# A change to a kernel

A Trainium2 kernel in raw Bass. Each change is traced through the code before it is run; then its result is given, and at the end why.

## The inputs

From the reference program:

~~~python
D_MODEL = 1024
BATCH = 1
SEQ = 1024
DEPTH = 1
GLA_HEADS = 4
GLA_V = D_MODEL // 2
GLA_DV = GLA_V // GLA_HEADS
GLA_DK = GLA_DV // 2
GLA_QK = GLA_HEADS * GLA_DK
GLA_GATE_RANK = 16
GLA_GATE_NORMALIZER = 16.0
HGRN_HEADS = 4
HGRN_V = D_MODEL - GLA_V
HGRN_DV = HGRN_V // HGRN_HEADS
HGRN_DK = 128
HGRN_K = HGRN_HEADS * HGRN_DK
MIX_WIDTH = GLA_V + HGRN_V
CHUNK = 64
D_FF = 4 * D_MODEL
N_MOD = 6
EPS = 1e-6
IN_SPLITS = (GLA_QK, GLA_QK, GLA_V, GLA_GATE_RANK, GLA_V,
             HGRN_K, HGRN_K, HGRN_V, HGRN_V)
IN_WIDTH = sum(IN_SPLITS)
IN_OFFSETS = [int(o) for o in np.cumsum(IN_SPLITS)[:-1]]
kernel_name = "hymba_style_gla_hgrn2_adaln_layer"
_drawn_inputs = setup_inputs
def setup_inputs(seed: int = 0) -> dict:
    key = jax.random.key(seed)
    ks = jax.random.split(key, 14)
    nrm = jax.random.normal
    f32 = jnp.float32
    return {
        "x": nrm(ks[0], (BATCH, SEQ, D_MODEL), f32),
        "c": nrm(ks[1], (BATCH, D_MODEL), f32),
        "w_ada": nrm(ks[2], (DEPTH, D_MODEL, N_MOD * D_MODEL), f32) * (D_MODEL ** -0.5),
        "b_ada": nrm(ks[3], (DEPTH, N_MOD * D_MODEL), f32) * 0.02,
        "w_in": nrm(ks[4], (DEPTH, D_MODEL, IN_WIDTH), f32) * (D_MODEL ** -0.5),
        "gla_gate_w2": nrm(ks[5], (DEPTH, GLA_GATE_RANK, GLA_QK), f32) * (GLA_GATE_RANK ** -0.5),
        "gla_gate_b2": nrm(ks[6], (DEPTH, GLA_QK), f32) * 0.02,
        "gla_norm_g": 1.0 + 0.02 * nrm(ks[7], (DEPTH, GLA_DV), f32),
        "hgrn_lb_logits": nrm(ks[8], (DEPTH + 1, HGRN_K), f32) * 0.1,
        "hgrn_norm_g": 1.0 + 0.02 * nrm(ks[9], (DEPTH, HGRN_DV), f32),
        "w_out": nrm(ks[10], (DEPTH, MIX_WIDTH, D_MODEL), f32) * (MIX_WIDTH ** -0.5),
        "w_mlp1": nrm(ks[11], (DEPTH, D_MODEL, D_FF), f32) * (D_MODEL ** -0.5),
        "w_mlp2": nrm(ks[12], (DEPTH, D_FF, D_MODEL), f32) * (D_FF ** -0.5),
        "final_norm_g": 1.0 + 0.02 * nrm(ks[13], (D_MODEL,), f32),
    }
def setup_inputs(seed=0):
    import zlib
    import numpy as np
    out = dict(_drawn_inputs(seed))
    spreads = {}
    factors = {'gla_gate_b2': 8.0,
     'gla_norm_g': 8.0,
     'hgrn_lb_logits': 8.0,
     'hgrn_norm_g': 8.0,
     'final_norm_g': 2.838}
    for name, (base, spread) in spreads.items():
        noise = np.random.default_rng([zlib.crc32(name.encode()), seed]).standard_normal(out[name].shape)
        drawn = base * np.exp(spread * noise) if base else spread * noise
        out[name] = __import__('jax').numpy.asarray(drawn.astype(out[name].dtype))
    for name, factor in factors.items():
        out[name] = (out[name] * factor).astype(out[name].dtype)
    return out
~~~

## The kernel

This version passes the check below. Parts that the changes do not touch are left out, as marked.

~~~python
from contextlib import ExitStack
import concourse.bass as bass
from concourse import mybir
F32 = mybir.dt.float32
F32R = mybir.dt.float32r
U8 = mybir.dt.uint8
U32 = mybir.dt.uint32
ACT = mybir.ActivationFunctionType
ALU = mybir.AluOpType
P = 128
D = 1024
T = 1024
KT = D // P
HALF = T // 2
CH = 64
NC = T // CH
TT = T // P
# ... lines 18 to 22 left out
U_OUT = 29
U_MLP = 37
U_END = 101
BLOCKS = DFF // D
R_ADA, R_C, R_LB, R_GG, R_GH, R_B2, ROWS = 0, 48, 56, 64, 65, 66, 68
def attention_steps(own, prev):
# ... lines 29 to 40 left out
    if prev == "H":
# ... lines 42 to 44 left out
        s[3] += [("o", 0, 0, 2)]
        s[4] += [("up", 2, 1, 3), ("up", 3, 1, 0), ("ss", 0, 0, 1)]
# ... lines 47 to 55 stand in the diff
    for step in s:
        for n, piece in enumerate(step):
# ... lines 58 to 60 left out
def before(kind, gi):
    if kind == "v":
        return (0, 2, 6)[gi] if isinstance(gi, int) and gi < 3 else 10 + 2 * (gi - 3)
    if kind == "k":
        return 0 if isinstance(gi, int) and gi < 1 else 2 * (gi - 1)
# ... lines 66 to 72 stand in the diff
        return (0, 0, 30)[gi] if isinstance(gi, int) and gi < 3 else 60 + 15 * (gi - 3)
    return (0, 0, 4)[gi] if isinstance(gi, int) and gi < 3 else 8 + 2 * (gi - 3)
def update_chunks(prev, q):
    per = 2 if prev == "P" else 4
    first = 2 * per * (q // 2) + q % 2
# ... lines 78 to 84 left out
def hybrid_layer(nc, x, c, w_ada, b_ada, w_in, gate_w2, gate_b2, gla_g, lb_logits, hgrn_g, w_out, w1, w2,
                 final_g, out):
    steps = {name: attention_steps(*kinds) for name, kinds in GROUPS.items()}
    with ExitStack() as ctx:
        sem = lambda name: ctx.enter_context(nc.semaphore(name))
        bank = lambda name: ctx.enter_context(nc.psum_tensor(name, [P, HALF], F32))
        def at(name, kb, shape, dt=F32):
            return nc.alloc_sbuf_tensor_at(name, shape, dt, offset=int((17 + kb) * 1024))
        xT = at("xT", 0, [P, KT, T])
        a_hi = at("a_hi", 32, [P, KT, T], F32R)
        a_lo = at("a_lo", 64, [P, KT, T], F32R)
        a_full = at("a_full", 64, [P, KT, T])
        h_hi = at("h_hi", 96, [P, KT, T], F32R)
        h_lo = at("h_lo", 128, [P, KT, T], F32R)
        h_full = at("h_full", 128, [P, KT, T])
        out_stage = at("out_stage", 96, [P, TT, D])
        mixed = at("mixed", 96, [P, 8, T])
        ada_slots = [at(f"ada_slot{i}", kb, [P, D]) for i, kb in enumerate((96, 100, 104, 108, 152, 156, 120))]
        ada_acc = at("ada_acc", 112, [P, 2 * D])
        glr = at("glr", 120, [RANK, T])
        cum = at("cum", 124, [P, T])
        rows = at("rows", 124, [ROWS, P])
# ... lines 107 to 110 left out
        x_stage = [at(f"x_stage{i}", 128 + 4 * i, [P, D]) for i in range(4)]
        v_nat = at("v_nat", 144, [P, 2, TT, P])
        masked = at("masked", 152, [P, 2, HALF])
        stat = at("stat", 156, [P, 2, HALF])
# ... lines 115 to 119 left out
        squares = at("squares", 184.5, [P, 4, HALF])
        k_nat = at("k_nat", 192.5, [P, 4, P])
        t0 = at("t0", 194.5, [P, T])
        t1 = at("t1", 198.5, [P, T])
        gain = at("gain", 194.5, [P, D])
        fin = at("fin", 198.5, [P, TT, 4])
        ones = at("ones", 202.5, [P, P])
        ident = at("ident", 203, [P, P])
# ... lines 128 to 130 left out
        mod = at("mod", 206, [P, 48])
        cols = at("cols", 206.1875, [P, ROWS])
        misc = at("misc", 206.46875, [P, 48])
        decay = at("decay", 206.6875, [P, NC])
        x_stat = at("x_stat", 206.6875, [P, TT])
# ... lines 136 to 138 left out
        eps, one = misc[:, 40:41], misc[:, 41:42]
        UB = [bank(f"unit_bank{i}") for i in range(4)]
        SB = [bank(f"small_bank{i}") for i in range(4)]
        rows_loaded, w2_loaded, gain_loaded = sem("rows_loaded"), sem("w2_loaded"), sem("gain_loaded")
        x_loaded = [sem(f"x_loaded{i}") for i in range(4)]
        ada_loaded = [sem(f"ada_loaded{i}") for i in range(7)]
# ... lines 145 to 161 stand in the diff
        forget_ready, hk_ready, q_silu = sem("forget_ready"), sem("hk_ready"), sem("q_silu")
        log_a, cum_ready, d_mid, d_last = sem("log_a"), sem("cum_ready"), sem("d_mid"), sem("d_last")
        e_q, e_k, e_end, e_cum = sem("e_q"), sem("e_k"), sem("e_end"), sem("e_cum")
        k_rel_ready, k_end_ready = sem("k_rel_ready"), sem("k_end_ready")
        q_rel_ready, q_cum_ready, decay_ready = sem("q_rel_ready"), sem("q_cum_ready"), sem("decay_ready")
        mask_zero = sem("mask_zero")
# ... lines 168 to 174 stand in the diff
        def row(t, k):
            return t[:, k] if isinstance(k, int) else t[:, bass.ds(k, 1)].rearrange("p a b -> p (a b)")
        def col(t, j):
            return t[:, j:j + 1] if isinstance(j, int) else t[:, bass.ds(j, 1)]
        def flat(t):
            return t.rearrange("p a b -> p (a b)")
# ... lines 181 to 188 left out
        def eight(e, pair, first=IN_TURN, last=IN_TURN):
# ... lines 190 to 193 left out
        def is_pair(i, i0):
            return isinstance(i, int) and i == i0
# ... lines 196 to 218 left out
        def _(sp):
            def load_x(t):
                if t >= 4:
                    sp.wait_ge(filled["x"], 2 * (t - 3))
                    sp.wait_ge(x_squared, t - 3)
                sp.dma_start(x_stage[t % 4][:, :], x[0, t * P:(t + 1) * P, :]).then_inc(x_loaded[t % 4], 16)
# ... lines 225 to 229 left out
            def load_ada(n):
                slot, added = ada_slot(n)
                if added:
                    sp.wait_ge(ada_added, added)
                if n == 32:
                    sp.wait_ge(filled["z"], 4)
                g, k, h = ada_piece(n)
                if g == 0:
                    src = w_ada[0, k * P:(k + 1) * P, 0:2 * D].rearrange("p (a n) -> p a n", a=2)
                    sp.dma_start(ada_slots[slot][:, :].rearrange("p (a n) -> p a n", a=2),
                                 src[:, :, h * (D // 2):(h + 1) * (D // 2)]).then_inc(ada_loaded[slot], 16)
                else:
                    sp.dma_start(ada_slots[slot][:, :], w_ada[0, k * P:(k + 1) * P, (2 * g + h) * D:(2 * g + h + 1) * D]
                                 ).then_inc(ada_loaded[slot], 16)
            for t in range(3):
                load_x(t)
            for src, r0, n in ((b_ada[0], R_ADA, 48), (c[0], R_C, 8), (lb_logits.rearrange("l n -> (l n)"), R_LB, 8),
# ... lines 247 to 260 stand in the diff
            pair_cols = [GQ, GV, GV + P, GK + P, GQ + P, GV + 2 * P, GV + 3 * P]
            head_cols = [HF, HQ, HI, GG]
# ... lines 263 to 279 left out
            with sp.Fori(0, BLOCKS) as b:
                with sp.Fori(0, KT // 2) as i:
                    for j in range(2):
                        load_unit(16 * b + 2 * i + U_MLP + j, (U_MLP + j) % 2, w1, 0, b * D + i * (2 * P) + j * P)
                with sp.Fori(0, KT // 2) as i:
                    for j in range(2):
# ... lines 286 to 295 stand in the diff
                pool.wait_ge(whi_ready, u + 1)
                pool.tensor_tensor(w_lo[slot][:, :, :], raw[slot][:, :, :], w_hi[slot][:, :, :].bitcast(F32),
                                   ALU.subtract).then_inc(wlo_ready, 1)
            pool.memset(ones[:, :], 1.0).then_inc(consts, 1)
            pool.memset(ident[:, :], 0.0).then_inc(consts, 1)
# ... lines 301 to 309 left out
            pool.memset(causal[0:CH, CH:P], 0.0).then_inc(consts, 1)
            pool.memset(state[:, 0, :], 0.0).then_inc(consts, 1)
# ... lines 312 to 318 stand in the diff
                    pool.tensor_tensor(tok(lo[:, k], half), tok(full[:, k], half), tok(hi[:, k], half).bitcast(F32),
# ... lines 320 to 331 stand in the diff
                low(u, u % 2)
            with pool.Fori(0, 4) as i:
                for j in range(4):
                    low(4 * i + 13 + j, (1 + j) % 2)
# ... lines 336 to 341 left out
            pool.memset(t1[:, :], 0.0).then_inc(sum2, 1)
# ... lines 343 to 361 left out
        def _(act):
            def high(u, slot, loads):
                act.wait_ge(raw_loaded[slot], 16 * loads)
                if not isinstance(u, int) or u >= 2:
                    act.wait_ge(unit_filled[1], u - 1)
                act.activation(w_hi[slot][:, :, :], raw[slot][:, :, :], ACT.Copy).then_inc(whi_ready, 1)
            def high_of(u):
# ... lines 369 to 411 stand in the diff
            high_of(2)
            def group(name, gi, h):
# ... lines 414 to 421 left out
                def finished(kind):
                    total = sum(p[0] == kind for x in s for p in x)
                    if total:
                        act.wait_ge(filled[kind], before(kind, gi) + total)
# ... lines 426 to 541 left out
            def high_of_pair(u, i, j):
                high(2 * i + u + j + 2, (u + j) % 2, i + ((u + j + 2) // 2 + 1))
# ... lines 544 to 568 stand in the diff
                    if behind:
                        m, half, n = behind.pop()
                        act.wait_ge(hid_sq, 16 * b + n + 1)
                        act.activation(tok(row(a_hi, m), half), tok(row(a_full, m), half), ACT.Copy
                                       ).then_inc(hid_hi, 1)
                def up_pair(i, order):
                    for idx, (j, half) in enumerate(order):
                        m = 2 * i + j
                        if is_pair(i, 0) and j == 0:
                            act.wait_ge(unit_read[half], 16 * b + U_MLP)
                        act.wait_ge(unit_filled[half], 16 * b + m + U_MLP + 1)
# ... lines 580 to 597 left out
            for t in range(TT + 1):
                if t < TT:
                    for j in range(2):
                        if t >= 2:
                            act.wait_ge(y_squared, 2 * t + j - 3)
                        act.wait_ge(filled["y"], 2 * t + j + 1)
                        act.activation(squares[:, 2 * (t % 2) + j, :], y_bank(t, j), ACT.Square, accum_out=fin[:, t, j:j + 1]
# ... lines 605 to 614 stand in the diff
                return pe.matmul(out_ap, left, right, start=start, stop=stop)
            def half_unit(u, j, half, hi, lo, ready=None, tiles=range(KT)):
                dst = UB[(2 * j + half) % 4]
                if tiles[0] == 0:
                    if not isinstance(u, int) or u >= 2:
                        pe.wait_ge(unit_read[half], u - 1)
                    pe.wait_ge(wlo_ready, u + 1)
                for k in tiles:
                    if ready:
                        ready(k, half)
                    wh, wl = w_hi[j % 2][:, k, :], w_lo[j % 2][:, k, :]
                    ah, al = tok(hi[:, k], half), tok(lo[:, k], half)
                    product(dst[:, :], wh, ah, k == 0, False)
                    product(dst[:, :], wh, al, False, False)
                    mm = product(dst[:, :], wl, ah, False, k == KT - 1)
                if tiles[-1] == KT - 1:
                    mm.then_inc(unit_filled[half], 1)
            def split_ready(use):
                def ready(k, half):
                    if use == 0:
                        n = 4 * (k // 4) + 2 * half + (k % 4) // 2 + 1
                    else:
                        n = 8 * use + 4 * half + k // 2 + 1
                    pe.wait_ge(lo_dve if k % 2 else lo_pool, n)
                return ready
            def turn(src, b):
# ... lines 641 to 658 stand in the diff
                    mm = product(SB[b][:, :], w2s[:, gi * P:(gi + 1) * P], tok(glr, half))
                elif kind == "v":
                    if which == 0:
# ... lines 662 to 664 left out
                    mm = turn([vT[which][:, t * P:(t + 1) * P] for t in range(4 * half, 4 * half + 4)], b)
                elif kind == "k":
                    pe.wait_ge(k_end_ready, gi)
                    mm = turn([k_end[:, t * P:(t + 1) * P] for t in range(4 * half, 4 * half + 4)], b)
                elif kind == "sc":
                    pe.wait_ge(k_rel_ready, gi)
                    pe.wait_ge(q_rel_ready, gi)
                    for i in range(4):
                        t = slice((4 * half + i) * P, (4 * half + i + 1) * P)
                        mm = product(SB[b][:, i * P:(i + 1) * P], k_rel[mine, t], q_rel[mine, t])
                elif kind == "up":
                    pe.wait_ge(read["k"], before("k", gi) + half + 1)
                    pe.wait_ge(read["v"], before("v", gi) + (half + 1 if prev == "P" else 0))
                    for place, n in enumerate(update_chunks(prev, which)):
                        r = slice(CH * (n % 2), CH * (n % 2) + CH)
                        dst = SB[b][:, place * P * width:(place + 1) * P * width]
                        mm = product(dst, k_nat[r, (n // 2) % 4, :], v_nat[r, 0:width, n // 2, :])
                elif kind == "o":
                    at_n = (2 * half + which) if prev == "P" else half
                    pe.wait_ge(read["sc"], before("sc", gi) + at_n + 1)
                    pe.wait_ge(read["up"], before("chunks", gi) + (8 * half + 7) * width)
                    pe.wait_ge(q_cum_ready, gi)
                    slot = which if prev == "P" else half
                    for i in range(4):
# ... lines 689 to 691 left out
                        for cc in range(2):
                            n = 2 * t + cc
                            mm = product(SB[b][:, i * P + cc * CH:i * P + cc * CH + CH], state[mine, n, :],
                                         q_cum[mine, n * CH:(n + 1) * CH], False, cc == 1)
                else:
                    pe.wait_ge(o_squared, before("o", gi) + n + 1)
# ... lines 698 to 706 stand in the diff
                        pe.wait_ge(read["x"], 2 * t + j - 1)
                    turn([x_stage[t % 4][:, (4 * j + i) * P:(4 * j + i + 1) * P] for i in range(4)], j
                         ).then_inc(filled["x"], 1)
# ... lines 710 to 724 stand in the diff
                for half in range(2):
                    half_unit(u, u, half, a_hi, a_lo, split_ready(0), range(4, KT))
            def group(name, gi, h):
# ... lines 728 to 735 left out
                for jj in range(8):
# ... lines 737 to 740 left out
                    if not (name == "P0" and j == 0):
                        half_unit(u0 + j, 1 + j, half, a_hi, a_lo)
                    for p in steps[name][jj]:
                        b = p[3]
# ... lines 745 to 751 stand in the diff
                                pe.wait_ge(read[kind], before("chunks" if kind == "up" else kind, gi))
# ... lines 753 to 776 stand in the diff
                    for idx, (j, half) in enumerate(order):
                        u = 16 * b + 2 * i + U_MLP + 8 + j
                        if last and is_pair(i, 3) and idx == 3:
                            turn_back(0)
# ... lines 781 to 787 stand in the diff
                eight(pe, up_pair, first=BY_HALVES)
                eight(pe, down_pair, last=BY_HALVES if last else IN_TURN)
            def turn_back(t):
                pe.wait_ge(unit_read[t // 4], U_END)
                if t == 2:
                    pe.wait_ge(unit_read[1], U_END - 1)
                for j in range(2):
                    if t >= 3:
                        pe.wait_ge(read["y"], 2 * (t - 3) + j + 1)
                    for i in range(4):
                        mm = pe.transpose(y_bank(t, j)[:, i * P:(i + 1) * P], xT[:, 4 * j + i, t * P:(t + 1) * P],
# ... lines 799 to 805 stand in the diff
            def split_low(n, full, hi, lo, half, k):
                dve.wait_ge(split_hi, n)
                dve.tensor_tensor(tok(lo[:, k], half), tok(full[:, k], half), tok(hi[:, k], half).bitcast(F32),
                                  ALU.subtract).then_inc(lo_dve, 1)
            def add_ada(n):
                g, k, h = ada_piece(n)
                wait_ada(dve, n)
# ... lines 813 to 844 stand in the diff
            l0, l1 = cols[:, R_LB:R_LB + 4], cols[:, R_LB + 4:R_LB + 8]
            then(dve.tensor_tensor(lb_m, l0, l1, ALU.max))
# ... lines 847 to 852 left out
            then(dve.tensor_tensor(lb_s, lb_e[:, 0:4], lb_e[:, 4:8], ALU.add))
            then(dve.reciprocal(lb_s, lb_s))
# ... lines 855 to 888 stand in the diff
            def group(name, gi, h):
                own, prev = GROUPS[name]
                s = steps[name]
                def finished(kind):
                    total = sum(p[0] == kind for x in s for p in x)
                    if total:
                        dve.wait_ge(filled[kind], before(kind, gi) + total)
                def read_out(slot):
# ... lines 897 to 903 stand in the diff
                        if kind == "z":
                            dve.wait_ge(z_abs, n + 1)
                            dve.tensor_scalar(tok(cum, half), SB[b][:, :], col(cols, R_B2 + gi), 0.0, ALU.add, ALU.min
                                              ).then_inc(read["z"], 1)
                        elif kind == "sc":
                            dve.wait_ge(filled["sc"], n + 1)
# ... lines 910 to 913 left out
                            dve.copy_predicated(masked[:, slot_, :].rearrange("p (a b) -> p a b", a=4),
                                                causal[:, :].bitcast(U32)[:, None, :].broadcast_to([P, 4, P]),
                                                SB[b][:, :].rearrange("p (a b) -> p a b", a=4)
                                                ).then_inc(read["sc"], 1)
                        elif kind == "up":
# ... lines 919 to 922 left out
                            done = before("chunks", gi)
# ... lines 924 to 1031 left out
            def residual(u, u_ring, gate_col, m, half, first):
                if first:
                    dve.wait_ge(unit_read[half], u)
                dve.wait_ge(unit_filled[half], u + 1)
                dst = tok(row(xT, m), half)
# ... lines 1037 to 1042 stand in the diff
                    if k < KT:
                        dve.tensor_tensor(tok(h_full[:, k], half), tok(xT[:, k], half), tok(t0, half), ALU.mult
                                          ).then_inc(normalised, 1)
                    if k >= 3 and k % 2:
                        split_low(32 + half * KT + k - 1, h_full, h_hi, h_lo, half, k - 2)
            def out_pair(i, order):
                for idx, (j, half) in enumerate(order):
# ... lines 1050 to 1056 stand in the diff
            def mlp_block(b, last):
                behind = []
                def low_hidden():
                    if behind:
                        m, half, n = behind.pop()
                        dve.wait_ge(hid_hi, 16 * b + n + 1)
                        dve.tensor_tensor(tok(row(a_lo, m), half), tok(row(a_full, m), half),
                                          tok(row(a_hi, m), half).bitcast(F32), ALU.subtract).then_inc(hid_lo, 1)
                def up_pair(i, order):
                    for idx, (j, half) in enumerate(order):
                        m = 2 * i + j
                        dve.wait_ge(unit_read[half], 16 * b + m + U_MLP + 1)
                        t = tok(row(a_full, m), half)
                        dve.tensor_tensor(t, t, t, ALU.mult).then_inc(hid_sq, 1)
# ... lines 1071 to 1082 left out
            def last_norm(tiles):
                for t in tiles:
                    if t < TT:
                        dve.wait_ge(y_squared, 2 * t + 2)
# ... lines 1087 to 1092 stand in the diff
                            cols_ = slice(j * HALF, (j + 1) * HALF)
                            dve.scalar_tensor_tensor(out_stage[:, t - 1, cols_], y_bank(t - 1, j), fin[:, t - 1, 3:4],
                                                     gain[:, cols_], ALU.mult, ALU.mult).then_inc(read["y"], 1)
# ... lines 1096 to 1117 left out
~~~

## The check

Each version is built for the chip and then run in the instruction-level simulator with its race detector on. The run must end, and the outputs must be finite and agree with the reference within bounds. A version can fail by a data race, a semaphore race, a deadlock, NaN or inf, wrong values, a read of memory that it has not written, or a refusal by the build. The simulator fills memory that was never written with NaN and refuses most reads of bytes that still belong to an earlier tile.

## Change 1, to the kernel above

~~~diff
--- before.py
+++ after.py
@@ -47,9 +47,11 @@
         s[5] += [("o", 0, 1, 2)]
         s[6] += [("ss", 0, 1, 3)]
     if own == "P" and prev is None:
-        s[6] += [("ada", 1, 0, 2)]
+        s[6] += [("ada", 1, 0, 2), ("ada", 1, 1, 3)]
+        s[7] += [("ada", 1, 2, 2), ("ada", 1, 3, 3)]
     if own == "H" and prev == "P":
-        s[5] += [("ada", 2, 0, 0)]
+        s[5] += [("ada", 2, 0, 0), ("ada", 2, 1, 1)]
+        s[6] += [("ada", 2, 2, 2), ("ada", 2, 3, 3)]
     if own in "PH":
         s[7] += [("v", 0, 0, 0), ("v", 0, 1, 1)]
     seen = {}
@@ -66,7 +68,7 @@
     if kind == "z":
         return 2 * gi
     if kind == "ada":
-        return (2, 3, 3)[gi] if isinstance(gi, int) and gi < 3 else 4
+        return (4, 8, 8)[gi] if isinstance(gi, int) and gi < 3 else 12
     if kind == "up":
         return (0, 0, 8)[gi] if isinstance(gi, int) and gi < 3 else 16 + 4 * (gi - 3)
     if kind == "chunks":
@@ -145,17 +147,17 @@
         raw_loaded = [sem(f"raw_loaded{i}") for i in range(2)]
         consts, setup = sem("consts"), sem("setup")
         cond_ready, lb_exp = sem("cond_ready"), sem("lb_exp")
-        x_squared, x_ln, x_rms, diag_ready = sem("x_squared"), sem("x_ln"), sem("x_rms"), sem("diag_ready")
+        x_squared, x_rms, x_inverse, diag_ready = sem("x_squared"), sem("x_rms"), sem("x_inverse"), sem("diag_ready")
         squares2, sum2, rms_ready = sem("squares2"), sem("sum2"), sem("rms_ready")
-        ada_added, scale_ready = sem("ada_added"), sem("scale_ready")
+        ada_added, ada_sum = sem("ada_added"), sem("ada_sum")
         normalised, modulated = sem("normalised"), sem("modulated")
-        modulated_late = sem("modulated_late")
+        scaled = sem("scaled")
         split_hi, lo_pool, lo_dve = sem("split_hi"), sem("lo_pool"), sem("lo_dve")
         whi_ready, wlo_ready = sem("whi_ready"), sem("wlo_ready")
         unit_filled = [sem(f"unit_filled{half}") for half in range(2)]
         unit_read = [sem(f"unit_read{half}") for half in range(2)]
         filled = {k: sem(f"{k}_filled") for k in ("rows", "x", "stat", "ada", "z", "v", "k", "sc", "up", "o", "ss", "y")}
-        read = {"rows": sem("cols_ready"), "x": sem("xT_ready"), "stat": sem("stat_ln"), "ada": sem("mod_ready"),
+        read = {"rows": sem("cols_ready"), "x": sem("xT_ready"), "stat": sem("stat_root"), "ada": sem("mod_ready"),
                 "z": sem("z_min"), "v": sem("v_ready"), "k": sem("k_nat_ready"), "sc": sem("masked_ready"),
                 "up": sem("state_ready"), "o": sem("o_copied"), "ss": sem("o_ln"), "y": sem("y_ready")}
         z_abs, z_exp, z_ln = sem("z_abs"), sem("z_exp"), sem("z_ln")
@@ -168,7 +170,7 @@
         o_squared, o_rms, normed = sem("o_squared"), sem("o_rms"), sem("normed")
         gate_silu, gated = sem("gate_silu"), sem("gated")
         hid_sq, hid_hi, hid_lo = sem("hid_sq"), sem("hid_hi"), sem("hid_lo")
-        y_squared, y_sum, y_ln, y_rms = sem("y_squared"), sem("y_sum"), sem("y_ln"), sem("y_rms")
+        y_squared, y_sum, y_rms, y_inverse = sem("y_squared"), sem("y_sum"), sem("y_rms"), sem("y_inverse")
         stored = sem("stored")
         def tok(t, half):
             return t[:, half * HALF:(half + 1) * HALF]
@@ -247,14 +249,13 @@
                                (gla_g[0], R_GG, 1), (hgrn_g[0], R_GH, 1), (gate_b2[0], R_B2, 2)):
                 sp.dma_start(rows[r0:r0 + n, :], src.rearrange("(r n) -> r n", n=P)).then_inc(rows_loaded, 16)
             sp.dma_start(w2s[:, :], gate_w2[0]).then_inc(w2_loaded, 16)
-            for t in range(3, 5):
+            for t in range(3, TT):
                 load_x(t)
             load_unit(0, 0, w_in, 0, GLR)
-            load_x(5)
+            for n in range(4):
+                load_ada(n)
             load_unit(1, 1, w_in, 0, GK)
-            for t in range(6, TT):
-                load_x(t)
-            for n in range(16):
+            for n in range(4, 16):
                 load_ada(n)
             for n in range(16, 20):
                 load_ada(n)
@@ -286,10 +287,14 @@
                         load_unit(16 * b + 2 * i + U_MLP + 8 + j, (U_MLP + j) % 2, w2, b * D, i * (2 * P) + j * P)
             sp.dma_start(gain[:, :], final_g.rearrange("(a n) -> a n", a=1).broadcast_to([P, D])
                          ).then_inc(gain_loaded, 16)
-            for t in range(TT):
+            for t in range(TT - 1):
                 sp.wait_ge(read["y"], 2 * (t + 1))
                 sp.dma_start(out[0, t * P:(t + 1) * P, :], out_stage[:, t, :]).then_inc(stored, 16)
-            sp.wait_ge(stored, 16 * TT)
+            for j in range(2):
+                sp.wait_ge(read["y"], 2 * TT - 1 + j)
+                sp.dma_start(out[0, D - P:D, j * HALF:(j + 1) * HALF],
+                             out_stage[:, TT - 1, j * HALF:(j + 1) * HALF]).then_inc(stored, 16)
+            sp.wait_ge(stored, 16 * (TT + 1))
         @block.gpsimd
         def _(pool):
             def low(u, slot):
@@ -312,7 +317,6 @@
             pool.memset(eps, EPS).then_inc(consts, 1)
             pool.memset(one, 1.0).then_inc(consts, 1)
             low(0, 0)
-            low(1, 1)
             def low_tiles(n, full, hi, lo, half, tiles):
                 for i, k in enumerate(tiles):
                     pool.wait_ge(split_hi, n + 2 * i + 1)
@@ -320,12 +324,11 @@
                                        ALU.subtract).then_inc(lo_pool, 1)
             pool.wait_ge(rms_ready, 2)
             pool.wait_ge(read["x"], 16)
-            for k in range(KT):
+            for k in range(4):
                 pool.tensor_tensor(a_full[:, k], xT[:, k], t0[:, :], ALU.mult).then_inc(normalised, 1)
-                if k == 5:
-                    low_tiles(0, a_full, a_hi, a_lo, 0, (0, 2))
-                if k == 6:
-                    low_tiles(4, a_full, a_hi, a_lo, 1, (0, 2))
+            low(1, 1)
+            for half in range(2):
+                low_tiles(4 * half, a_full, a_hi, a_lo, half, (0, 2))
             for half in range(2):
                 low_tiles(8 + 4 * half, a_full, a_hi, a_lo, half, (4, 6))
             for u in range(2, 13):
@@ -369,43 +372,47 @@
                 high(u, u % 2, u // 2 + 1)
             def high_tile(full, hi, half, k):
                 act.activation(tok(hi[:, k], half), tok(full[:, k], half), ACT.Copy).then_inc(split_hi, 1)
-            def modulate(n, n0, full, hi, shift, scale, half, tiles):
+            def root_table(j):
+                act.activation(col(misc, j), eps, ACT.Sqrt)
+            def modulate(n, n0, full, hi, shift, scale, half, tiles, ready=normalised):
                 for i in range(len(tiles) + 1):
                     if i < len(tiles):
                         k = tiles[i]
-                        act.wait_ge(normalised, n0 + i + 1)
+                        act.wait_ge(ready, n0 + i + 1)
                         act.activation(tok(full[:, k], half), tok(full[:, k], half), ACT.Identity,
-                                       bias=col(mod, shift + k), scale=col(mod, scale + k)).then_inc(modulated, 1)
+                                       bias=col(mod, shift + k), scale=1.0 if scale is None else col(mod, scale + k)
+                                       ).then_inc(modulated, 1)
                     if i:
                         act.wait_ge(modulated, n + i)
                         high_tile(full, hi, half, tiles[i - 1])
+            def square_x(t):
+                act.wait_ge(x_loaded[t % 4], 16 * (t // 4 + 1))
+                if t >= 2:
+                    act.wait_ge(x_squared, t - 1)
+                act.activation(flat(squares[:, 2 * (t % 2):2 * (t % 2) + 2, :]), x_stage[t % 4][:, :], ACT.Square,
+                               accum_out=x_stat[:, t:t + 1]).then_inc(x_squared, 1)
+            for t in range(2):
+                square_x(t)
             act.wait_ge(read["rows"], 1)
             act.activation(cond_t, cols[:, R_C:R_C + 8], ACT.Tanh, scale=0.5).then_inc(cond_ready, 1)
             act.wait_ge(setup, 3)
             act.activation(lb_e, lb_e, ACT.Exp).then_inc(lb_exp, 1)
             act.wait_ge(consts, 11)
-            for t in range(TT):
-                act.wait_ge(x_loaded[t % 4], 16 * (t // 4 + 1))
-                if t >= 2:
-                    act.wait_ge(x_squared, t - 1)
-                act.activation(flat(squares[:, 2 * (t % 2):2 * (t % 2) + 2, :]), x_stage[t % 4][:, :], ACT.Square,
-                               accum_out=x_stat[:, t:t + 1]).then_inc(x_squared, 1)
-                if t in (5, 7):
-                    high_of((t - 5) // 2)
+            root_table(42)
+            for t in range(2, TT):
+                square_x(t)
             act.wait_ge(x_squared, TT)
-            act.activation(x_stat[:, :], x_stat[:, :], ACT.Ln, bias=eps, scale=1.0 / D).then_inc(x_ln, 1)
-            act.wait_ge(x_ln, 1)
-            act.activation(x_stat[:, :], x_stat[:, :], ACT.Exp, scale=-0.5).then_inc(x_rms, 1)
+            act.activation(x_stat[:, :], x_stat[:, :], ACT.Sqrt, bias=eps, scale=1.0 / D).then_inc(x_rms, 1)
+            high_of(0)
             for half in range(2):
                 act.wait_ge(filled["stat"], half + 1)
                 act.activation(tok(t0, half), SB[2 + half][:, :], ACT.Copy).then_inc(rms_ready, 1)
-            act.wait_ge(scale_ready, 1)
+            high_of(1)
+            act.wait_ge(read["ada"], 2)
             for half in range(2):
                 modulate(4 * half, 0, a_full, a_hi, 0, 8, half, (0, 1, 2, 3))
             for half in range(2):
-                for k in range(4, KT):
-                    act.wait_ge(modulated_late, 4 * half + k - 3)
-                    high_tile(a_full, a_hi, half, k)
+                modulate(8 + 4 * half, 4 * half, a_full, a_hi, 0, None, half, (4, 5, 6, 7), scaled)
             for half in range(2):
                 act.wait_ge(unit_filled[half], 1)
                 act.activation(tok(glr, half), UB[half][0:RANK, :], ACT.Copy).then_inc(unit_read[half], 1)
@@ -544,25 +551,24 @@
             def out_pair(i, order):
                 for idx, (j, half) in enumerate(order):
                     if is_pair(i, 3) and idx == 3:
-                        inverse_rms(0)
-                        act.wait_ge(scale_ready, 3)
-                        modulate(8, KT, h_full, h_hi, 24, 32, 0, (0, 1, 2))
+                        root(0)
+                        act.wait_ge(read["ada"], 12)
+                        modulate(16, 4, h_full, h_hi, 24, 32, 0, (0, 1, 2))
                     act.wait_ge(unit_read[half], 2 * i + j + U_OUT + 1)
                     if not is_pair(i, 0):
                         act.wait_ge(sum2, 4 * i + idx - 2)
                     act.activation(squares[:, idx, :], tok(row(xT, 2 * i + j), half), ACT.Square).then_inc(squares2, 1)
                     if half == 1:
                         high_of_pair(U_OUT, i, j)
-            def inverse_rms(half):
+            def root(half):
                 act.wait_ge(filled["stat"], 2 + half + 1)
-                act.activation(tok(t0, half), SB[2 + half][:, :], ACT.Ln, bias=eps, scale=1.0 / D
+                act.activation(tok(t0, half), SB[2 + half][:, :], ACT.Sqrt, bias=eps, scale=1.0 / D
                                ).then_inc(read["stat"], 1)
-                act.wait_ge(read["stat"], half + 1)
-                act.activation(tok(t0, half), tok(t0, half), ACT.Exp, scale=-0.5).then_inc(rms_ready, 1)
+            root_table(43)
             eight(act, out_pair, last=BY_HALVES)
-            modulate(11, KT + 3, h_full, h_hi, 24, 32, 0, (3, 4, 5, 6, 7))
-            inverse_rms(1)
-            modulate(16, 2 * KT, h_full, h_hi, 24, 32, 1, tuple(range(KT)))
+            modulate(19, 7, h_full, h_hi, 24, 32, 0, (3, 4, 5, 6, 7))
+            root(1)
+            modulate(24, 12, h_full, h_hi, 24, 32, 1, tuple(range(KT)))
             def mlp_block(b, last):
                 behind = []
                 def high_hidden():
@@ -605,10 +611,8 @@
                                        ).then_inc(y_squared, 1)
                 if t > 0:
                     act.wait_ge(y_sum, t)
-                    act.activation(fin[:, t - 1, 3:4], fin[:, t - 1, 2:3], ACT.Ln, bias=eps, scale=1.0 / D
-                                   ).then_inc(y_ln, 1)
-                    act.wait_ge(y_ln, t)
-                    act.activation(fin[:, t - 1, 3:4], fin[:, t - 1, 3:4], ACT.Exp, scale=-0.5).then_inc(y_rms, 1)
+                    act.activation(fin[:, t - 1, 3:4], fin[:, t - 1, 2:3], ACT.Sqrt, bias=eps, scale=1.0 / D
+                                   ).then_inc(y_rms, 1)
         @block.tensor
         def _(pe):
             def product(out_ap, left, right, start=True, stop=True):
@@ -641,18 +645,15 @@
                 for i, tile in enumerate(src):
                     mm = pe.transpose(SB[b][:, i * P:(i + 1) * P], tile, ident[:, :])
                 return mm
-            def ada(g, b):
-                first, n, done = (8 * g[1], 8, 8 * (g[1] + 1)) if isinstance(g, tuple) else (0, 16, 16 * (g + 1))
-                pe.wait_ge(ada_added, done)
-                for j in range(n):
-                    mm = product(SB[b][:, j:j + 1], ada_acc[:, (first + j) * P:(first + j + 1) * P], ones[:, 0:1])
-                mm.then_inc(filled["ada"], 1)
+            def ada(g, q, b):
+                pe.wait_ge(ada_added, 8 * (q // 2 + 1) if g == 0 else 16 * (g + 1))
+                turn([ada_acc[:, (4 * q + j) * P:(4 * q + j + 1) * P] for j in range(4)], b).then_inc(filled["ada"], 1)
             def step(prev, p, gi, u0):
                 kind, which, half, b, n = p
                 mine = slice(CH * which, CH * which + CH) if prev == "P" else slice(0, P)
                 width = 2 if prev == "P" else 1
                 if kind == "ada":
-                    return ada(which, b)
+                    return ada(which, half, b)
                 if kind == "z":
                     pe.wait_ge(unit_read[half], 1)
                     pe.wait_ge(w2_loaded, 16)
@@ -698,9 +699,10 @@
                     mm = product(SB[b][:, :], ones[:, :], stat[:, which, :])
                 mm.then_inc(filled[kind], 1)
             pe.wait_ge(consts, 11)
-            pe.wait_ge(rows_loaded, 16 * 6)
-            pe.transpose(SB[2][:, 0:ROWS], rows[:, :], ident[0:ROWS, 0:ROWS]).then_inc(filled["rows"], 1)
             for t in range(TT):
+                if t == 2:
+                    pe.wait_ge(rows_loaded, 16 * 6)
+                    pe.transpose(SB[2][:, 0:ROWS], rows[:, :], ident[0:ROWS, 0:ROWS]).then_inc(filled["rows"], 1)
                 pe.wait_ge(x_loaded[t % 4], 16 * (t // 4 + 1))
                 for j in range(2):
                     if t:
@@ -710,15 +712,17 @@
             def token_sums(half):
                 product(SB[2 + half][:, :], ones[:, :], tok(t1, half)).then_inc(filled["stat"], 1)
             pe.wait_ge(read["rows"], 1)
+            pe.wait_ge(diag_ready, 1)
             for half in range(2):
-                pe.wait_ge(diag_ready, 4 * half + 4)
                 token_sums(half)
-            pe.wait_ge(rms_ready, 1)
-            ada((0, 0), 2)
+            pe.wait_ge(rms_ready, 2)
+            for q in range(2):
+                ada(0, q, 2 + q)
             for half in range(2):
                 half_unit(0, 0, half, a_hi, a_lo, split_ready(0), range(4))
-            pe.wait_ge(rms_ready, 2)
-            ada((0, 1), 3)
+            pe.wait_ge(read["x"], 16)
+            for q in range(2, 4):
+                ada(0, q, q - 2)
             for half in range(2):
                 half_unit(1, 1, half, a_hi, a_lo, split_ready(0), range(4))
             for u in range(2):
@@ -745,7 +749,7 @@
                         if b in used:
                             pe.wait_ge(read[used[b][0]], reads(prev, used[b], gi))
                         elif name == "P0":
-                            kind, count = (("x", 16), ("x", 16), ("ada", 1), ("ada", 2))[b]
+                            kind, count = (("ada", 3), ("ada", 4), ("ada", 1), ("ada", 2))[b]
                             pe.wait_ge(read[kind], count)
                         else:
                             for kind in sorted(before_bank[b]):
@@ -753,24 +757,35 @@
                         used[b] = p
                         step(prev, p, gi, u0)
             groups(pe, group)
+            def pair_by_tiles(u, u_ring, hi, lo, ready, sums=None):
+                for half in range(2):
+                    for tiles in (range(4), range(4, KT)):
+                        for j in range(2):
+                            half_unit(u + j, u_ring + j, half, hi, lo, ready if j == 0 else None, tiles)
+                        if sums and half == 0 and tiles[0] == 0:
+                            pe.wait_ge(sum2, 17)
+                            token_sums(1)
             def out_pair(i, order):
+                if is_pair(i, 0):
+                    return pair_by_tiles(U_OUT, U_OUT, a_hi, a_lo, split_ready(1))
                 for idx, (j, half) in enumerate(order):
-                    if is_pair(i, 3) and idx == 3:
+                    u = 2 * i + U_OUT + j
+                    if is_pair(i, 3) and idx == 2:
+                        half_unit(u, U_OUT + j, half, a_hi, a_lo, None, range(5))
                         pe.wait_ge(read["o"], before("o", 7))
                         pe.wait_ge(read["ss"], before("ss", 7))
                         pe.wait_ge(sum2, 4 * 3 + 3)
                         token_sums(0)
-                    half_unit(2 * i + U_OUT + j, U_OUT + j, half, a_hi, a_lo,
-                              split_ready(1) if is_pair(i, 0) and j == 0 else None)
+                        half_unit(u, U_OUT + j, half, a_hi, a_lo, None, range(5, KT))
+                    else:
+                        half_unit(u, U_OUT + j, half, a_hi, a_lo)
             eight(pe, out_pair, first=BY_HALVES, last=BY_HALVES)
             def mlp_block(b, last):
                 def up_pair(i, order):
+                    if b_first and is_pair(i, 0):
+                        return pair_by_tiles(U_MLP, U_MLP, h_hi, h_lo, split_ready(2), True)
                     for idx, (j, half) in enumerate(order):
-                        if b_first and is_pair(i, 0) and idx == 1:
-                            pe.wait_ge(sum2, 17)
-                            token_sums(1)
-                        half_unit(16 * b + 2 * i + U_MLP + j, U_MLP + j, half, h_hi, h_lo,
-                                  split_ready(2) if b_first and is_pair(i, 0) and j == 0 else None)
+                        half_unit(16 * b + 2 * i + U_MLP + j, U_MLP + j, half, h_hi, h_lo)
                 def hidden_ready(k, half):
                     pe.wait_ge(hid_lo, 16 * b + (2 * half + k if k < 2 else 2 * k + half) + 1)
                 def down_pair(i, order):
@@ -781,7 +796,9 @@
                             turn_back(1)
                             half_unit(u, U_MLP + j, half, a_hi, a_lo, None, range(4))
                             turn_back(2)
-                            half_unit(u, U_MLP + j, half, a_hi, a_lo, None, range(4, KT))
+                            half_unit(u, U_MLP + j, half, a_hi, a_lo, None, range(4, 7))
+                            turn_back(3)
+                            half_unit(u, U_MLP + j, half, a_hi, a_lo, None, range(7, KT))
                         else:
                             half_unit(u, U_MLP + j, half, a_hi, a_lo, hidden_ready if is_pair(i, 0) and j == 0 else None)
                 b_first = isinstance(b, int) and b == 0
@@ -799,7 +816,7 @@
                                           ident[:, :])
                     mm.then_inc(filled["y"], 1)
             mlp_blocks(pe, mlp_block)
-            for t in range(3, TT):
+            for t in range(4, TT):
                 turn_back(t)
         @block.vector
         def _(dve):
@@ -813,32 +830,34 @@
                 src, acc = ada_slots[ada_slot(n)[0]][:, :], ada_acc[:, h * D:(h + 1) * D]
                 if k == 0:
                     if g:
-                        dve.wait_ge(filled["ada"], g + 1)
+                        dve.wait_ge(filled["ada"], 4 * g)
                     dve.tensor_scalar(acc, src, col(cond, k), None, ALU.mult).then_inc(ada_added, 1)
                 else:
                     dve.wait_ge(ada_added, n if g == 0 else n - 1)
                     dve.scalar_tensor_tensor(acc, src, col(cond, k), acc, ALU.mult, ALU.add).then_inc(ada_added, 1)
-            def finish_first_ada(h):
-                two = lambda t: t[:, 0:16].rearrange("p (a n) -> p a n", a=2)[:, :, 4 * h:4 * h + 4]
-                dve.wait_ge(filled["ada"], h + 1)
-                dve.tensor_tensor(two(mod), SB[2 + h][:, 0:8].rearrange("p (a n) -> p a n", a=2), two(cols), ALU.add
-                                  ).then_inc(read["ada"], 1)
-                dve.wait_ge(read["ada"], h + 1)
-                at_ = 8 + 4 * h
-                dve.tensor_scalar(mod[:, at_:at_ + 4], mod[:, at_:at_ + 4], 1.0, None, ALU.add).then_inc(scale_ready, 1)
-            def finish_ada(g):
-                dve.wait_ge(filled["ada"], g + 2)
-                dve.tensor_tensor(mod[:, 16 * g:16 * g + 16], SB[0 if g == 2 else 2][:, 0:16],
-                                  cols[:, 16 * g:16 * g + 16], ALU.add).then_inc(read["ada"], 1)
-                if g == 2:
-                    dve.wait_ge(read["ada"], g + 2)
-                    dve.tensor_scalar(mod[:, 32:40], mod[:, 32:40], 1.0, None, ALU.add).then_inc(scale_ready, 1)
+            def finish_ada(g, q, b):
+                n = 4 * g + q
+                at_ = 8 * (q % 2) + 4 * (q // 2) if g == 0 else 16 * g + 4 * q
+                dst = mod[:, at_:at_ + 4]
+                dve.wait_ge(filled["ada"], n + 1)
+                dve.tensor_reduce(dst, SB[b][:, :].rearrange("p (a n) -> p a n", a=4), mybir.AxisListType.X, ALU.add
+                                  ).then_inc(ada_sum, 1)
+                dve.wait_ge(ada_sum, n + 1)
+                dve.scalar_tensor_tensor(dst, dst, 1.0 if at_ in (8, 12, 32, 36) else 0.0, cols[:, at_:at_ + 4],
+                                         ALU.add, ALU.add).then_inc(read["ada"], 1)
             chain = [0]
             def then(ins, wait=True):
                 ins.then_inc(setup, 1)
                 chain[0] += 1
                 if wait:
                     dve.wait_ge(setup, chain[0])
+            def copy_x(t):
+                for j in range(2):
+                    dve.wait_ge(filled["x"], 2 * t + j + 1)
+                    dve.tensor_copy(xT[:, 4 * j:4 * j + 4, t * P:(t + 1) * P],
+                                    SB[j][:, :].rearrange("p (a b) -> p a b", a=4)).then_inc(read["x"], 1)
+            for t in range(2):
+                copy_x(t)
             dve.wait_ge(filled["rows"], 1)
             dve.tensor_copy(cols[:, :], SB[2][:, 0:ROWS]).then_inc(read["rows"], 1)
             dve.wait_ge(read["rows"], 1)
@@ -855,34 +874,36 @@
             then(dve.tensor_tensor(lb_m, lb_e[:, 0:4], lb_s, ALU.mult))
             then(dve.tensor_scalar(f_scale, lb_m, -0.5, 0.5, ALU.mult, ALU.add))
             then(dve.tensor_tensor(f_bias, lb_m, f_scale, ALU.add))
-            for t in range(TT):
-                for j in range(2):
-                    dve.wait_ge(filled["x"], 2 * t + j + 1)
-                    dve.tensor_copy(xT[:, 4 * j:4 * j + 4, t * P:(t + 1) * P],
-                                    SB[j][:, :].rearrange("p (a b) -> p a b", a=4)).then_inc(read["x"], 1)
-            add_ada(0)
+            for t in range(2, TT):
+                copy_x(t)
             dve.wait_ge(x_rms, 1)
+            dve.reciprocal(x_stat[:, :], x_stat[:, :]).then_inc(x_inverse, 1)
+            dve.wait_ge(x_inverse, 1)
             dve.wait_ge(consts, 11)
-            for t in range(TT):
-                dve.tensor_scalar(t1[:, t * P:(t + 1) * P], ident[:, :], x_stat[:, t:t + 1], None, ALU.mult
-                                  ).then_inc(diag_ready, 1)
-            for n in range(1, 16):
+            dve.tensor_tensor(t1[:, :].rearrange("p (a n) -> p a n", a=TT), ident[:, :][:, None, :].broadcast_to([P, TT, P]),
+                              x_stat[:, :].rearrange("p (a n) -> p a n", n=1).broadcast_to([P, TT, P]), ALU.mult
+                              ).then_inc(diag_ready, 1)
+            for n in range(16):
                 add_ada(n)
-                if n == 9:
-                    finish_first_ada(0)
-                if n >= 12:
-                    i = n - 12
-                    split_low(2 * i + 2, a_full, a_hi, a_lo, i // 2, 1 + 2 * (i % 2))
-            finish_first_ada(1)
-            dve.wait_ge(scale_ready, 2)
+                if n == 8:
+                    finish_ada(0, 0, 2)
+                    finish_ada(0, 1, 3)
+                if n in (11, 13):
+                    i = (n - 11) // 2
+                    split_low(2 * i + 2, a_full, a_hi, a_lo, 0, 1 + 2 * i)
+            for i in range(2):
+                split_low(2 * i + 6, a_full, a_hi, a_lo, 1, 1 + 2 * i)
+            finish_ada(0, 2, 0)
+            finish_ada(0, 3, 1)
+            dve.wait_ge(rms_ready, 2)
+            dve.wait_ge(read["ada"], 4)
             for half in range(2):
-                for k in range(4, KT + 1):
+                for k in range(4, KT + 2):
                     if k < KT:
-                        dve.wait_ge(normalised, k + 1)
-                        dve.tensor_scalar(tok(a_full[:, k], half), tok(a_full[:, k], half), col(mod, 8 + k), col(mod, k),
-                                          ALU.mult, ALU.add).then_inc(modulated_late, 1)
-                    if k in (6, 8):
-                        split_low(8 + 4 * half + k - 4, a_full, a_hi, a_lo, half, k - 1)
+                        dve.scalar_tensor_tensor(tok(a_full[:, k], half), tok(xT[:, k], half), col(mod, 8 + k),
+                                                 tok(t0, half), ALU.mult, ALU.mult).then_inc(scaled, 1)
+                    if k in (7, 9):
+                        split_low(8 + 4 * half + k - 5, a_full, a_hi, a_lo, half, k - 2)
             for n in range(16, 20):
                 add_ada(n)
             next_ada = [20]
@@ -897,7 +918,7 @@
                     for p in s[slot]:
                         kind, which, half, b, _ = p
                         if kind == "ada":
-                            finish_ada(which)
+                            finish_ada(which, half, b)
                         if kind not in ("up", "sc", "ss", "z"):
                             continue
                         n = before(kind, gi) + p[4]
@@ -1037,6 +1058,9 @@
                 dve.scalar_tensor_tensor(dst, UB[(2 * u_ring + half) % 4][:, :], col(mod, gate_col + m), dst,
                                          ALU.mult, ALU.add).then_inc(unit_read[half], 1)
             def normalise(half, tiles):
+                if tiles[0] == 0:
+                    dve.wait_ge(read["stat"], half + 1)
+                    dve.reciprocal(tok(t0, half), tok(t0, half)).then_inc(rms_ready, 1)
                 dve.wait_ge(rms_ready, 3 + half)
                 dve.wait_ge(unit_read[half], U_MLP)
                 for k in tiles:
@@ -1050,7 +1074,7 @@
                     if is_pair(i, 3) and idx == 3:
                         normalise(0, (0, 1, 2))
                     residual(2 * i + U_OUT + j, U_OUT + j, 16, 2 * i + j, half, is_pair(i, 0) and j == 0)
-            dve.wait_ge(read["ada"], 4)
+            dve.wait_ge(read["ada"], 12)
             eight(dve, out_pair, first=BY_HALVES, last=BY_HALVES)
             normalise(0, range(3, KT + 2))
             normalise(1, range(KT + 2))
@@ -1087,6 +1111,8 @@
                         dve.tensor_tensor(fin[:, t, 2:3], fin[:, t, 0:1], fin[:, t, 1:2], ALU.add).then_inc(y_sum, 1)
                     if t > 0:
                         dve.wait_ge(y_rms, t)
+                        dve.reciprocal(fin[:, t - 1, 3:4], fin[:, t - 1, 3:4]).then_inc(y_inverse, 1)
+                        dve.wait_ge(y_inverse, t)
                         if t == 1:
                             dve.wait_ge(gain_loaded, 16)
                         for j in range(2):
~~~

### Trace

1. Hunks in order.
- attention_steps: "ada" becomes four pieces per group, banks 2,3,2,3 (P0) and 0,1,2,3 (first H); `before("ada")` becomes 4,8,8,12.
- Semaphores: x_inverse, ada_sum, scaled, y_inverse appear; scale_ready, modulated_late and the ln ones go.
- SP: x loads come first, ada 0 to 3 go before unit 1, and the last store is split.
- Pool: four normalised tiles, `low(1, 1)` moved.
- ACT: Sqrt replaces Ln and Exp; `modulate` takes `ready`; `root`, `root_table`.
- PE: ada by transposes; rows at t == 2; `pair_by_tiles`; token_sums(0) moved; turn_back(3) earlier.
- DVE: finish_ada by tensor_reduce, one diag operation, late tiles through `scaled`, reciprocals.

2. Ada arithmetic. `acc` holds per-partition partial sums. The old matmul with ones summed partitions; now `turn` transposes four 128-column blocks and tensor_reduce over X sums the 128 free elements, giving [P,4]. For g = 0 the load packs two 512-column pieces per h, so q = 0,1,2,3 are shift 0-3, scale 0-3, shift 4-7, scale 4-7. `8 * (q % 2) + 4 * (q // 2)` gives 0, 8, 4, 12, which matches. The 1.0 is added at 8, 12 and at 32, 36, the same columns as before. `ada_sum` reaches n+1 = 4g+q+1 in issue order. VectorE may read one PSUM input, and there is only one.

3. Is ada_acc overwritten while PE still reads? g = 1 starts after `filled["ada"]` 4 and g = 2 after 8, each after all four transposes of the previous group. At n = 32, SP already waits for `filled["z"]` 4, which lies in a later group than P0's slot 7, so the later completion of group 1 adds no new cycle there.

4. Banks at setup. SB[2] carries rows, then token sums, then q0; SB[3] carries token sums, then q1. PE waits read rows, then `rms_ready` 2. SB[0] and SB[1] take q2 and q3 after read x 16. P0 waits ada 3, 4, 1, 2 for banks 0 to 3, matching the readers. `read["ada"]` comes after the reduce through ada_sum, so the bank is free by then.

5. Setup deadlock? DVE copies x 0 and 1, then waits for rows. PE transposes x 0 and 1, then rows. ACT squares 0 and 1, then Tanh. SP issues the row loads before x 3, and load_x(7) needs filled x 8 and x_squared 4, which follow the rows work and need no later DMA. ACT then does Sqrt, high_of(0), the two copies, high_of(1), and waits ada 2. SP reaches unit 0, ada 0-3 and unit 1 without needing ACT's modulation. DVE adds 0 to 8, then finishes q0 and q1, whose transposes need rms_ready 2. No cycle.

6. Diagonal: ident broadcast to [P,8,128] times x_stat broadcast to the same shape fills all of t1 once; `diag_ready` 1 covers both halves. x_stat is inverted first, with x_inverse waited. Sqrt then reciprocal gives the old power -1/2.

7. Split counters. ACT makes split_hi 1-4, 5-8, 9-12, 13-16. Pool waits 1,3,5,7,9,11,13,15. DVE waits 2,4 at n = 11,13, then 6,8, then 10,12,14,16. PE wants lo counts 1,2 / 3,4 / 5,6 / 7,8, the order both engines produce. Modulated bases are 0, 4, 8, 12, 16, 19, 24; normalised is 4 from Pool, then h bases 4, 7, 12. These agree.

8. Late tiles: DVE writes a_full k 4 to 7 from xT and t0. Its own xT copies are closed by filled ada 3, since PE waited read x 16 before that transpose. t0 is closed by rms_ready 2. The ACT bias columns 4 to 7 are closed because scaled follows `dve.wait_ge(read["ada"], 4)`. DVE split at k = 7 needs split_hi 10, needing scaled 3 of that half, already issued; k = 9 needs all four, also issued. Is a_full rewritten early by Pool? Its last split waits split_hi 15, which ACT reaches only after scaled 8.

9. Steps in groups: P0 bank 2 is reused in slot 7 after read ada 5, bank 3 after 6, and both are provided by slot 6. The lines that call read_out for slot 7, and the first H group's other pieces, are left out. The generic bank waits use piece numbers and before(), which agree with finish_ada's counts.

10. pair_by_tiles: unit 30 starts before unit 29's half 0 ends. It needs unit_read 29 and wlo_ready 31, which come from unit 28 and the early weight split. For 37 and 38, high(38) comes at the end of ACT's out_pair and depends on no result of unit 37. j = 1 waits for no tiles itself but follows j = 0 over the same tiles on the same queue. Banks for 37 and 38 are 2+half and half, distinct. unit_filled order per half is unchanged. token_sums(1) after sum2 17 needs only the sixteen squares.

11. token_sums(0) at idx 2 waits sum2 15, one memset plus 14 squares: three pairs and both half 0 tiles. Those were produced before idx 2, so no cycle. ACT's root(0) at idx 3 then feeds DVE's reciprocal through read stat 1; rms_ready goes to 3, then 4. `normalise(0, range(3, ...))` skips the second reciprocal.

12. Sqrt table touches: misc columns 42 and 43 are written and eps 40 read after consts 11. The vectors in the left-out definitions cannot be seen whole, but cond, cond_t, lb_e and four sets of four add to 40 columns.

13. turn_back(3) inside the last half unit waits read y 1 and 2. That needs ACT's t = 1 turn, fed by turn_back(1), and DVE's last_norm for t = 1 ahead of its last residual. The call site is left out; last_norm takes a `tiles` argument, so it is called in parts. Were only tile 0 handled first, this would hang; the printed lines do not show it.

14. Final norm: y_rms, reciprocal, y_inverse, then the multiply, each waited. Stores: seven of 16 plus two of 16 equals 16 * (TT + 1), with read y 15 and 16.

15. No fault follows from the printed lines. The riskiest new access is DVE's late read of xT and t0, closed by filled ada 3 and rms_ready 2; the unseen DVE call sites for slot 7 and last_norm leave some risk of a hang. The forecast is a pass.

Verdict before the run: it passes the check (chance of passing: 77 in 100).

### Result

The version passed the check.

## Why change 1 passed

A near version deadlocked:

~~~text
DeadlockException: Deadlock detected!
simulate(): machine quiescent with 36 timeline(s) still parked — deadlock:
  core 0 I-121: parked on SemWait { wait: SyncWait { sync_type: semaphore, id: 120, ant_name: Some("x_squared"), wait_mode: sem_ge_imm, wait_value: Some(1), wait_reg: None }, receive_overhead_ns: 0 }
  core 0 I-2113: parked on SemWait { wait: SyncWait { sync_type: semaphore, id: 154, ant_name: Some("xT_ready"), wait_mode: sem_ge_imm, wait_value: Some(1), wait_reg: None }, receive_overhead_ns: 29 }
[cut]
~~~

From that version to this one:

~~~diff
--- before.py
+++ after.py
@@ -386,4 +386,12 @@
                         act.wait_ge(modulated, n + i)
                         high_tile(full, hi, half, tiles[i - 1])
+            def square_x(t):
+                act.wait_ge(x_loaded[t % 4], 16 * (t // 4 + 1))
+                if t >= 2:
+                    act.wait_ge(x_squared, t - 1)
+                act.activation(flat(squares[:, 2 * (t % 2):2 * (t % 2) + 2, :]), x_stage[t % 4][:, :], ACT.Square,
+                               accum_out=x_stat[:, t:t + 1]).then_inc(x_squared, 1)
+            for t in range(2):
+                square_x(t)
             act.wait_ge(read["rows"], 1)
             act.activation(cond_t, cols[:, R_C:R_C + 8], ACT.Tanh, scale=0.5).then_inc(cond_ready, 1)
@@ -392,10 +400,6 @@
             act.wait_ge(consts, 11)
             root_table(42)
-            for t in range(TT):
-                act.wait_ge(x_loaded[t % 4], 16 * (t // 4 + 1))
-                if t >= 2:
-                    act.wait_ge(x_squared, t - 1)
-                act.activation(flat(squares[:, 2 * (t % 2):2 * (t % 2) + 2, :]), x_stage[t % 4][:, :], ACT.Square,
-                               accum_out=x_stat[:, t:t + 1]).then_inc(x_squared, 1)
+            for t in range(2, TT):
+                square_x(t)
             act.wait_ge(x_squared, TT)
             act.activation(x_stat[:, :], x_stat[:, :], ACT.Sqrt, bias=eps, scale=1.0 / D).then_inc(x_rms, 1)
@@ -848,4 +852,11 @@
                 if wait:
                     dve.wait_ge(setup, chain[0])
+            def copy_x(t):
+                for j in range(2):
+                    dve.wait_ge(filled["x"], 2 * t + j + 1)
+                    dve.tensor_copy(xT[:, 4 * j:4 * j + 4, t * P:(t + 1) * P],
+                                    SB[j][:, :].rearrange("p (a b) -> p a b", a=4)).then_inc(read["x"], 1)
+            for t in range(2):
+                copy_x(t)
             dve.wait_ge(filled["rows"], 1)
             dve.tensor_copy(cols[:, :], SB[2][:, 0:ROWS]).then_inc(read["rows"], 1)
@@ -864,9 +875,6 @@
             then(dve.tensor_scalar(f_scale, lb_m, -0.5, 0.5, ALU.mult, ALU.add))
             then(dve.tensor_tensor(f_bias, lb_m, f_scale, ALU.add))
-            for t in range(TT):
-                for j in range(2):
-                    dve.wait_ge(filled["x"], 2 * t + j + 1)
-                    dve.tensor_copy(xT[:, 4 * j:4 * j + 4, t * P:(t + 1) * P],
-                                    SB[j][:, :].rearrange("p (a b) -> p a b", a=4)).then_inc(read["x"], 1)
+            for t in range(2, TT):
+                copy_x(t)
             dve.wait_ge(x_rms, 1)
             dve.reciprocal(x_stat[:, :], x_stat[:, :]).then_inc(x_inverse, 1)
~~~

The most fragile place is the start-up order. PE now transposes the rows inside its x loop, at `if t == 2:`, so tiles 0 and 1 come first. Tile 1 reuses SB[0] and SB[1], and PE waits on `pe.wait_ge(read["x"], 2 * t + j - 1)`, which is 1 for t = 1, j = 0. Only DVE raises read["x"], whose semaphore is `xT_ready`. The rule, from the code, is that each engine meets its waits in its own order.

In the passing version, `for t in range(2):` with `copy_x(t)` stands before `dve.wait_ge(filled["rows"], 1)`. DVE gives four increments; PE's waits of 1 and 2 pass and it reaches the rows.

The near version had all x copies after the rows wait. DVE waited for rows, PE for `xT_ready` 1: a cycle. The message shows that wait with value 1; of the printed waits on read["x"], only PE's at t = 1, j = 0 has that value. The `x_squared` wait of 1 is likely SP's load_x(4), `sp.wait_ge(x_squared, t - 3)`: ACT stood at `act.wait_ge(read["rows"], 1)` with its squares still behind it. This is a consequence: rows need only tiles 0 and 1 and the row loads, all issued before load_x(4). By the code the DVE move alone breaks the cycle (not run).

On a chip. No chip run of this version is shown, and a pass in the simulator leaves that open.

The trace in hindsight. Step 5 decided it: "DVE copies x 0 and 1, then waits for rows" and "PE transposes x 0 and 1, then rows" are the orders that avoid the near version's cycle, although it did not quote PE's wait of 1 on read["x"]. Its load_x(7) values recount to 8 and 4. 

Steps 3, 9, 12 and 13 rested partly on left-out lines: the placing of z, the later slot calls and `reads`, the misc column definitions, and the call site of `last_norm`. The pass settles in the simulator step 13's doubt of a hang at `turn_back(3)` and step 9's doubt about slot 7.

To carry over. When a transpose or other producer is moved inside an engine's loop, list the waits that the loop meets before it. Check that the engine that satisfies them does so before its own wait for that producer.
